# A change to a kernel

A Trainium2 kernel in Tile for eight cores. Each change is traced through the code before it is run; then its result is given, and at the end why.

## The inputs

From the reference program:

~~~python
D_MODEL = 1024
BATCH = 1
SEQ = 1024
DEPTH = 1
D_MIX = D_MODEL
SB_HEADS = 8
HEAD_DIM = 64
SB_WIDTH = SB_HEADS * HEAD_DIM
CONV_GROUPS = 8
CONV_WIDTH = D_MIX - SB_WIDTH
CONV_K = 3
SB_BLOCK = 128
N_KEYS = 128
N_EXPERTS = N_KEYS * N_KEYS
PEER_HEADS = 8
PEER_DK = 256
D_HALF = PEER_DK // 2
PEER_TOPK = 16
PEER_CHUNK = 128
EPS = 1e-6
kernel_name = "hymba_sb_conv_peer_block"
_drawn_inputs = setup_float32
def setup_float32(seed: int = 0) -> dict:
    key = jax.random.key(0)
    ks = jax.random.split(key, 14)
    f32 = jnp.float32
    nrm = lambda k, shape, s: jax.random.normal(k, shape, f32) * s
    gain = lambda k, shape: 1.0 + 0.02 * jax.random.normal(k, shape, f32)
    return {
        "x": jax.random.normal(ks[0], (BATCH, SEQ, D_MODEL), f32),
        "mix_norm_g": gain(ks[1], (DEPTH, D_MODEL)),
        "w_in": nrm(ks[2], (DEPTH, D_MODEL, 3 * SB_WIDTH + 3 * CONV_WIDTH), D_MODEL ** -0.5),
        "conv_w": nrm(ks[3], (DEPTH, CONV_K, CONV_WIDTH), 0.5),
        "conv_b": nrm(ks[4], (DEPTH, CONV_WIDTH), 0.02),
        "attn_out_g": gain(ks[5], (DEPTH, SB_WIDTH)),
        "conv_out_g": gain(ks[6], (DEPTH, CONV_WIDTH)),
        "w_out": nrm(ks[7], (DEPTH, D_MIX, D_MODEL), D_MIX ** -0.5),
        "ffn_norm_g": gain(ks[8], (DEPTH, D_MODEL)),
        "peer_wq": nrm(ks[9], (DEPTH, D_MODEL, PEER_HEADS * PEER_DK), D_MODEL ** -0.5),
        "peer_keys": nrm(ks[10], (DEPTH, 2, PEER_HEADS, N_KEYS, D_HALF), D_HALF ** -0.5),
        "peer_u": nrm(ks[11], (DEPTH, N_EXPERTS, D_MODEL), D_MODEL ** -0.5),
        "peer_v": nrm(ks[12], (DEPTH, N_EXPERTS, D_MODEL), 0.5),
        "final_norm_g": gain(ks[13], (D_MODEL,)),
    }
def setup_float32(seed=0):
    import zlib
    import numpy as np
    out = dict(_drawn_inputs(seed))
    spreads = {}
    factors = {}
    for name, (base, spread) in spreads.items():
        noise = np.random.default_rng([zlib.crc32(name.encode()), seed]).standard_normal(out[name].shape)
        drawn = base * np.exp(spread * noise) if base else spread * noise
        out[name] = __import__('jax').numpy.asarray(drawn.astype(out[name].dtype))
    for name, factor in factors.items():
        out[name] = (out[name] * factor).astype(out[name].dtype)
    return out
def setup_inputs():
    return {k: jnp.asarray(v).astype(jnp.bfloat16) for k, v in setup_float32(0).items()}
~~~

## The kernel

This version passes the check below.

~~~python
import concourse.bass as bass
from concourse import mybir
ACT = mybir.ActivationFunctionType
OP = mybir.AluOpType
BF = mybir.dt.bfloat16
F32 = mybir.dt.float32
I32 = mybir.dt.int32
AX = mybir.AxisListType
GROUPS = [list(range(8))]
def input_shard_spec():
    return {
        "peer_u": (None, ("core_a", "core_b", "hbm"), None),
        "peer_v": (None, ("core_a", "core_b", "hbm"), None),
    }
def kernel(tc, ins, outs):
    nc = tc.nc
    x_d = ins["x"][0]
    w_in_d = ins["w_in"][0]
    w_out_d = ins["w_out"][0]
    wq_d = ins["peer_wq"][0]
    keys_d = ins["peer_keys"][0]
    u_d = ins["peer_u"][0]
    v_d = ins["peer_v"][0]
    out_d = outs[0][0]
    pid = nc.sync.partition_id()
    def exchange(out_ap, in_ap, **pat):
        with tc.collective(replica_groups=GROUPS, shared_outs=[out_ap], sems=1) as cc:
            (recv,) = cc.sems
            inc = cc.remote_dma_broadcast_einops(out_ap, in_ap, remote_sem=recv, **pat)
            cc.wait_inc(recv, inc, acquire=[out_ap])
    pers_cm = tc.sbuf_pool(name="pers", bufs=1)
    pers = pers_cm.__enter__()
    ps_cm = tc.psum_pool(name="psum", bufs=1)
    ps = ps_cm.__enter__()
    def mm_tile(shape=(128, 512), dt=F32):
        return ps.tile(list(shape), dt, name="mm", tag="mm", bufs=3)
    def ut_tile(shape=(128, 8, 128), dt=BF):
        return ps.tile(list(shape), dt, name="ut", tag="ut", bufs=2)
    def av_tile(shape=(128, 512), dt=F32):
        return ps.tile(list(shape), dt, name="av", tag="av", bufs=1)
    def w_tile(shape=(128, 512), dt=F32):
        return ps.tile(list(shape), dt, name="wps", tag="wps", bufs=2)
    def after(inst, target):
        tc.add_manual_dep(inst.ins, target.ins.name, mybir.DependencyInfo(mybir.DependencyClass.Sync, mybir.DependencyReason.DATA), reason="order")
    ut_cm = tc.sbuf_pool(name="utp", bufs=1, side="right")
    utp = ut_cm.__enter__()
    wsrc = pers.tile([128, 512], BF, name="wsrc")
    nc.vector.memset(wsrc[:], 0.0)
    negones = pers.tile([128, 128], BF, name="negones")
    nc.vector.memset(negones[:], -1.0)
    df = pers.tile([128, 128], F32, name="df")
    di = ii = pers.tile([128, 128], I32, name="ii")
    nc.gpsimd.iota(di[:], [[1, 128]], base=0, channel_multiplier=-1)
    nc.vector.tensor_copy(df[:], di[:])
    ident = pers.tile([128, 128], BF, name="ident")
    nc.vector.tensor_single_scalar(ident[:], df[:], 0.0, op=OP.is_equal)
    mhalf = pers.tile([128, 1], F32, name="mhalf")
    nc.vector.memset(mhalf[:], -0.5)
    nc.gpsimd.iota(ii[:], [[1, 128]], base=0, channel_multiplier=0)
    cmask = pers.tile([128, 128], BF, name="cmask")
    negL = pers.tile([128, 128], BF, name="negL")
    half2 = pers.tile([128, 2], BF, name="half2")
    pair = pers.tile([128, 128], F32, name="pair")
    identf = pers.tile([128, 128], F32, name="identf")
    iot = pers.tile([128, 128, 16], BF, name="iot")
    sel = pers.tile([128, 4, 64], BF, name="sel")
    def consts_attention():
        nc.vector.tensor_single_scalar(cmask[:], df[:], 0.0, op=OP.is_gt)
        nc.vector.tensor_scalar(negL[:], df[:], 0.0, -1.0, op0=OP.is_le, op1=OP.mult)
        nc.vector.memset(half2[:], 0.0)
        nc.vector.memset(half2[0:64, 0:1], 1.0)
        nc.vector.memset(half2[64:128, 1:2], 1.0)
    def consts_late(tmp):
        iob = tmp.tile([128, 128], BF, name="iob")
        nc.vector.tensor_copy(iob[:], ii[:])
        nc.vector.tensor_copy(iot[:], iob[:].unsqueeze(2).to_broadcast([128, 128, 16]))
        pmi = tmp.tile([128, 64], I32, name="pmi")
        nc.gpsimd.iota(pmi[:], [[0, 64]], base=0, channel_multiplier=1)
        nc.vector.tensor_single_scalar(pmi[:], pmi[:], 15, op=OP.bitwise_and)
        pmf = tmp.tile([128, 64], F32, name="pmf")
        nc.vector.tensor_copy(pmf[:], pmi[:])
        iof = tmp.tile([128, 64], F32, name="iof")
        nc.vector.tensor_copy(iof[:], ii[:, 0:64])
        nc.vector.tensor_tensor(out=pmf[:], in0=iof[:], in1=pmf[:], op=OP.subtract)
        for pp in range(4):
            nc.vector.tensor_single_scalar(sel[:, pp, :], pmf[:], 16.0 * pp, op=OP.is_equal)
    UT = utp.tile([128, 16, 8, 128], BF, name="UT")
    xn_all = [utp.tile([128, 8, 8, 64], BF, name=f"xn_all{h}") for h in range(2)]
    xnT = [pers.tile([128, 8, 64], BF, name=f"xnT{h}") for h in range(2)]
    x1 = [pers.tile([128, 512], F32, name=f"x1_{h}") for h in range(2)]
    keysT = pers.tile([128, 16, 128], BF, name="keysT")
    fg = pers.tile([128, 512], BF, name="fg")
    gT = pers.tile([128, 24], F32, name="gT")
    cT = pers.tile([128, 4], F32, name="cT")
    def rstd(ms, scale, rows):
        t = pers.tile([128, ms.shape[1]], F32, name="rs_t", tag="rs_t", bufs=4)
        r = pers.tile([128, ms.shape[1]], F32, name="rs_r", tag="rs_r", bufs=4)
        nc.vector.tensor_scalar(t[:rows], ms, scale, 1e-6, op0=OP.mult, op1=OP.add)
        nc.gpsimd.tensor_tensor(out=r[:rows], in0=t[:rows], in1=mhalf[:rows].to_broadcast([rows, ms.shape[1]]), op=OP.pow)
        return r
    mid_cm = tc.sbuf_pool(name="mid", bufs=1)
    mid = mid_cm.__enter__()
    wq = mid.tile([128, 8, 2048], BF, name="wq", offset=0)
    wout = mid.tile([128, 8, 1024], BF, name="wout", offset=32768)
    us_cm = tc.sbuf_pool(name="ustp", bufs=1, side="right", reuse_waits="tile")
    us = us_cm.__enter__()
    fc_cm = tc.sbuf_pool(name="frontC", bufs=1)
    fc = fc_cm.__enter__()
    fa_cm = tc.sbuf_pool(name="frontA", bufs=1)
    fa = fa_cm.__enter__()
    graw = fc.tile([24, 128], BF, name="graw")
    nc.scalar.dma_start(out=graw[0:8, :], in_=ins["mix_norm_g"][0].rearrange("(r f) -> r f", r=8))
    nc.scalar.dma_start(out=graw[8:16, :], in_=ins["ffn_norm_g"][0].rearrange("(r f) -> r f", r=8))
    nc.scalar.dma_start(out=graw[16:24, 0:64], in_=ins["attn_out_g"][0].rearrange("(r f) -> r f", r=8))
    nc.scalar.dma_start(out=graw[16:24, 64:128], in_=ins["conv_out_g"][0].rearrange("(r f) -> r f", r=8))
    craw = fc.tile([4, 128], BF, name="craw")
    nc.gpsimd.memset(craw[:], 0.0)
    xt = []
    def load_x(n):
        t = mid.tile([128, 1024], BF, name=f"xt{n}", offset=2048 * n)
        nc.sync.dma_start(out=t[:], in_=x_d[n * 128:(n + 1) * 128, :])
        xt.append(t)
    wS = fa.tile([128, 8, 3, 2, 64], BF, name="wS")
    w_in_v = w_in_d.rearrange("(c p) (s f) -> p c s f", p=128, s=6)
    def load_w(s):
        nc.sync.dma_start(out=wS[:, :, s % 3, s // 3, :], in_=w_in_v[:, :, s, bass.ds(pid * 64, 64)])
    load_x(0)
    load_x(1)
    load_w(0)
    load_w(3)
    load_x(2)
    load_x(3)
    for s in (1, 4, 2, 5):
        load_w(s)
    nc.sync.dma_start(out=craw[0:3, 64:128], in_=ins["conv_w"][0][:, bass.ds(pid * 64, 64)])
    nc.sync.dma_start(out=craw[3:4, 64:128], in_=ins["conv_b"][:, bass.ds(pid * 64, 64)])
    for n in range(4, 8):
        load_x(n)
    selr = fa.tile([8, 4, 128], BF, name="selr")
    u_v = u_d.rearrange("(j e) d -> j e d", e=128)
    ust = []
    def load_u(j):
        t = us.tile([128, 1024], BF, name="ust", tag="ust", bufs=12)
        nc.sync.dma_start(out=t[:], in_=u_v[j])
        ust.append(t)
    x_own = []
    for h in range(2):
        t = fc.tile([128, 512], BF, name=f"xown{h}")
        for dh in range(2):
            nc.sync.dma_start(out=t[64 * dh:64 * dh + 64, :], in_=x_d[bass.ds(pid * 64 + 512 * h, 64), dh * 512:(dh + 1) * 512])
        x_own.append(t)
    for r0 in (0, 4):
        for part in range(2):
            nc.sync.dma_start(out=wout[64 * part:64 * part + 64, r0:r0 + 4], in_=w_out_d[512 * part + 64 * r0:512 * part + 64 * r0 + 256, :].rearrange("(r p) d -> p r d", p=64))
    for j in range(12):
        load_u(j)
    kraw = us.tile([128, 16, 128], BF, name="kraw")
    wq_v = wq_d.rearrange("(c p) n -> p c n", p=128)
    def load_wq(c, target):
        after(nc.sync.dma_start(out=wq[:, c, :], in_=wq_v[:, c, :]), target)
    def load_rest():
        for j in range(12, 16):
            load_u(j)
        for two in range(2):
            nc.sync.dma_start(out=kraw[:, two::2, :], in_=keys_d[two].rearrange("h n d -> n h d"))
        for dh in range(2):
            nc.sync.dma_start(out=fg[64 * dh:64 * dh + 64, :], in_=ins["final_norm_g"][dh * 512:(dh + 1) * 512].unsqueeze(0).to_broadcast([64, 512]))
    def ut_group(j, eng="v"):
        tp = ut_tile()
        for c in range(8):
            nc.tensor.transpose(tp[:, c, :], ust[j][:, c * 128:(c + 1) * 128], ident[:])
        if eng == "a":
            nc.scalar.copy(UT[:, j], tp[:])
        else:
            nc.vector.tensor_copy(UT[:, j], tp[:])
    def keys_group(q):
        tp = ut_tile()
        for k in range(8):
            nc.tensor.transpose(tp[:, k, :], kraw[:, q * 8 + k, :], ident[:])
        nc.vector.tensor_copy(keysT[:, q * 8:(q + 1) * 8, :], tp[:])
    ms_cm = tc.manual_schedule(engines={mybir.EngineType.PE, mybir.EngineType.DVE, mybir.EngineType.Activation})
    ms_cm.__enter__()
    def warm(n):
        wt = av_tile()
        for k in range(n):
            nc.tensor.matmul(wt[:], lhsT=negones[:], rhs=wsrc[:], start=True, stop=True)
    def gains():
        gps = ut_tile([128, 24])
        nc.tensor.transpose(gps[:], graw[:], ident[0:24, 0:24])
        nc.vector.tensor_copy(gT[:], gps[:])
    def conv_gains():
        gps = ut_tile([128, 4])
        nc.tensor.transpose(gps[:], craw[:], ident[0:4, 0:4])
        nc.vector.tensor_copy(cT[:], gps[:])
    g_mix, g_ffn, g_out = gT[:, 0:8], gT[:, 8:16], gT[:, 16:24]
    def scale_w(g):
        for c in range(8):
            w = wS[:, c, g]
            if c >= 5:
                nc.scalar.activation(w, w, ACT.Copy, scale=g_mix[:, c:c + 1])
            else:
                nc.vector.tensor_scalar(w, w, g_mix[:, c:c + 1], None, op0=OP.mult)
    xT = mid.tile([128, 8, 1024], BF, name="xT", offset=16384)
    pj = [fc.tile([128, 1024], BF, name=f"pj{g}") for g in range(3)]
    ssq = [fa.tile([128, 4], F32, name=f"ss{th}") for th in range(2)]
    rb = [fa.tile([128, 512], F32, name=f"rb{th}") for th in range(2)]
    def xtr(n, eng="v"):
        tp = ut_tile()
        for c in range(8):
            nc.tensor.transpose(tp[:, c, :], xt[n][:, c * 128:(c + 1) * 128], ident[:])
        (nc.scalar.copy if eng == "a" else nc.vector.tensor_copy)(xT[:, :, n * 128:(n + 1) * 128], tp[:])
    def sqx(n, eng="a"):
        acc = ssq[n // 4][:, n % 4:n % 4 + 1]
        if eng == "a":
            junk = fa.tile([128, 1024], BF, name="junk", tag="junk", bufs=1)
            nc.scalar.activation(junk[:], xt[n][:], ACT.Square, accum_out=acc)
        else:
            junkv = fa.tile([128, 1024], BF, name="junkv", tag="junkv", bufs=1)
            nc.vector.tensor_tensor_reduce(out=junkv[:], in0=xt[n][:], in1=xt[n][:], scale=1.0, scalar=0.0, op0=OP.mult, op1=OP.add, accum_out=acc)
    rrow = {}
    def rows_a(th):
        rrow[th] = rstd(ssq[th][:], 1.0 / 1024, 128)
    def rows_b(th):
        r = rrow[th]
        rhl = fa.tile([128, 8], BF, name="rhl", tag="rhl", bufs=2)
        nc.vector.tensor_copy(rhl[:, 0:4], r[:])
        nc.vector.tensor_tensor(out=rhl[:, 4:8], in0=r[:], in1=rhl[:, 0:4], op=OP.subtract)
        rTp = ut_tile([8, 128])
        nc.tensor.transpose(rTp[:], rhl[:], ident[:])
        rTs = fa.tile([8, 128], BF, name="rTs", tag="rTs", bufs=2)
        nc.vector.tensor_copy(rTs[:], rTp[:])
        rrow[th] = rTs
    def rows_c(th):
        rbp = w_tile()
        for k in range(4):
            nc.tensor.matmul(rbp[:, k * 128:(k + 1) * 128], lhsT=selr[:, k, :], rhs=rrow[th][:], start=True, stop=True)
        nc.scalar.copy(rb[th][:], rbp[:])
    pps = {}
    def proj_mm(th, g, hooks={}):
        sl = slice(th * 512, (th + 1) * 512)
        p = pps[th, g] = mm_tile()
        for c in range(8):
            if c in hooks:
                hooks[c](th)
            nc.tensor.matmul(p[:], lhsT=wS[:, c, g].rearrange("p a b -> p (a b)"), rhs=xT[:, c, sl], start=(c == 0), stop=(c == 7))
    def proj_ev(th, g):
        sl = slice(th * 512, (th + 1) * 512)
        p = pps[th, g]
        if g == 0:
            nc.vector.scalar_tensor_tensor(qz[0:64, sl], p[0:64], 0.125, rb[th][0:64], op0=OP.mult, op1=OP.mult)
            nc.vector.tensor_tensor(out=pj[0][64:128, sl], in0=p[64:128], in1=rb[th][64:128], op=OP.mult)
        else:
            nc.vector.tensor_tensor(out=pj[g][:, sl], in0=p[:], in1=rb[th][:], op=OP.mult)
    qz = fc.tile([128, 1024], BF, name="qz")
    nc.gpsimd.memset(qz[64:128, :], 0.0)
    vt = fc.tile([128, 8, 2, 64], BF, name="vt")
    def vtr(th):
        vps = ut_tile([128, 4, 64])
        for k in range(4):
            n = 4 * th + k
            nc.tensor.transpose(vps[:, k, :], pj[2][0:64, n * 128:(n + 1) * 128], ident[0:64, 0:64])
        nc.scalar.copy(vt[:, 4 * th:4 * th + 4], vps[:].unsqueeze(2).to_broadcast([128, 4, 2, 64]))
    consts_attention()
    nc.vector.tensor_single_scalar(identf[:], df[:], 0.0, op=OP.is_equal)
    nc.vector.tensor_copy(pair[:], identf[:])
    for po in (0, 64):
        nc.vector.tensor_copy(pair[po:po + 64, 64 - po:128 - po], identf[po:po + 64, po:po + 64])
    seltmp = fa.tile([8, 4], F32, name="seltmp")
    nc.vector.tensor_tensor(out=seltmp[:], in0=identf[0:8, 0:4], in1=identf[0:8, 4:8], op=OP.add)
    nc.vector.tensor_copy(selr[:], seltmp[:].unsqueeze(2).to_broadcast([8, 4, 128]))
    warm(8)
    xtr(0)
    sqx(0)
    xtr(1)
    sqx(1)
    gains()
    scale_w(0)
    xtr(2)
    sqx(2)
    xtr(3)
    sqx(3)
    rows_a(0)
    scale_w(1)
    proj_mm(0, 0)
    proj_mm(0, 1, {4: rows_b, 6: rows_c})
    proj_ev(0, 0)
    proj_ev(0, 1)
    xtr(4, "a")
    xtr(5, "a")
    scale_w(2)
    fb_cm = tc.sbuf_pool(name="frontB", bufs=1)
    fb = fb_cm.__enter__()
    send = fb.tile([128, 1024], BF, name="send")
    hi = slice(64, 128)
    u = fb.tile([128, 1026], BF, name="u")
    nc.vector.memset(u[hi, 0:2], 0.0)
    dg = fb.tile([128, 3, 128], BF, name="dg")
    def conv_taps():
        conv_gains()
        for k in range(3):
            nc.vector.tensor_scalar(dg[hi, k, :], ident[hi, :], cT[hi, k:k + 1], None, op0=OP.mult)
    def conv_u(h):
        a, b = 512 * h, 512 * h + 512
        nc.vector.tensor_tensor(out=u[hi, a + 2:b + 2], in0=pj[1][hi, a:b], in1=pj[2][hi, a:b], op=OP.mult)
    def conv_y(h):
        a, b = 512 * h, 512 * h + 512
        yp = w_tile()
        for k in range(3):
            nc.tensor.matmul(yp[:], lhsT=dg[hi, k, :], rhs=u[hi, a + k:b + k], start=(k == 0), stop=(k == 2))
        nc.vector.scalar_tensor_tensor(send[hi, a:b], yp[hi], cT[hi, 3:4], pj[0][hi, a:b], op0=OP.add, op1=OP.mult)
    kT = pj[1]
    sp, S = {}, {}
    def zs(h):
        nj = 4 * h + 4
        for j in reversed(range(nj)):
            c0 = max(0, 128 * j - 512 * h)
            zp = mm_tile()
            nc.tensor.matmul(zp[:, c0:512], lhsT=kT[:, j * 128:(j + 1) * 128], rhs=qz[:, 512 * h + c0:512 * h + 512], start=True, stop=True)
            s_ = fb.tile([128, 512], BF, name="sp", tag="sp", bufs=8)
            nc.scalar.activation(s_[:, c0:512], zp[:, c0:512], ACT.Softplus)
            diag = j >= 4 * h
            if diag:
                nc.vector.tensor_tensor(out=s_[:, c0:c0 + 128], in0=s_[:, c0:c0 + 128], in1=cmask[:], op=OP.mult)
            sp[h, j] = (s_, c0, diag)
            if j == nj - 1:
                S[h, j - 1] = s_
            elif j > 0:
                prev = S[h, j]
                nxt = fb.tile([128, 512], BF, name="S", tag="S", bufs=6)
                e0 = c0
                if diag:
                    e0 = c0 + 128
                    nc.vector.tensor_copy(nxt[:, c0:e0], s_[:, c0:e0])
                if e0 < 512:
                    nc.vector.tensor_tensor(out=nxt[:, e0:512], in0=prev[:, e0:512], in1=s_[:, e0:512], op=OP.add)
                S[h, j - 1] = nxt
    ats = {}
    def logits(h, j):
        s_, c0, diag = sp[h, j]
        lp = mm_tile()
        nc.tensor.matmul(lp[:, c0:512], lhsT=kT[:, j * 128:(j + 1) * 128], rhs=qz[:, 512 * h + c0:512 * h + 512], start=True, stop=False)
        if j < 4 * h + 3:
            c1 = sp[h, j + 1][1]
            nc.tensor.matmul(lp[:, c1:512], lhsT=negones[:], rhs=S[h, j][:, c1:512], start=False, stop=False)
        nc.tensor.matmul(lp[:, c0:512], lhsT=negL[:], rhs=s_[:, c0:512], start=False, stop=True)
        at = fb.tile([128, 512], BF, name="at", tag="at", bufs=3)
        nc.scalar.activation(at[:, c0:512], lp[:, c0:512], ACT.Exp)
        if diag:
            nc.vector.tensor_tensor(out=at[:, c0:c0 + 128], in0=at[:, c0:c0 + 128], in1=cmask[:], op=OP.min)
        ats[h, j] = at
    avp = {}
    def av(h, j):
        s_, c0, diag = sp[h, j]
        if j == 4 * h + 3:
            avp[h] = av_tile()
            nc.tensor.matmul(avp[h][:], lhsT=negones[:], rhs=wsrc[:], start=True, stop=False)
        nc.tensor.matmul(avp[h][:, c0:512], lhsT=vt[:, j].rearrange("p a b -> p (a b)"), rhs=ats[h, j][:, c0:512], start=False, stop=(j == 0))
    rvs = []
    def exch_o(h):
        nc.vector.tensor_copy(send[0:64, h * 512:(h + 1) * 512], avp[h][0:64])
        rv = fb.tile([128, 8, 64], BF, name="rv", tag="rv", bufs=1)
        exchange(rv[:], send[:, h * 512:(h + 1) * 512], rearrange="R p (S t) -> S p R t")
        rvs.append(rv)
    sqi = []
    def oproj(h):
        rv = rvs[h]
        rg = fb.tile([128, 8, 64], BF, name="rg", tag="rg", bufs=1)
        nc.vector.tensor_tensor(out=rg[:], in0=rv[:], in1=g_out.unsqueeze(2).to_broadcast([128, 8, 64]), op=OP.mult)
        sq = fb.tile([128, 8, 64], BF, name="sq", tag="sq", bufs=1)
        sqi.append(nc.vector.tensor_tensor(out=sq[:], in0=rv[:], in1=rv[:], op=OP.mult))
        sps = ut_tile([128, 2], F32)
        wps = [w_tile() for _ in range(2)]
        for r in range(8):
            for part in range(2):
                rows_ = slice(64 * part, 64 * part + 64)
                for dh in range(2):
                    nc.tensor.matmul(wps[part][64 * dh:64 * dh + 64, :], lhsT=rg[rows_, r, :], rhs=wout[rows_, r, dh * 512:(dh + 1) * 512], start=(r == 0), stop=(r == 7))
            if r == 1:
                for dh in range(2):
                    for r2_ in range(8):
                        nc.tensor.matmul(sps[64 * dh:64 * dh + 64], lhsT=sq[:, r2_, :], rhs=half2[:], start=(r2_ == 0), stop=(r2_ == 7))
        rr = rstd(sps[:], 1.0 / 512, 128)
        acc = x1[h]
        nc.vector.scalar_tensor_tensor(acc[:], wps[0][:], rr[:, 0:1], x_own[h][:], op0=OP.mult, op1=OP.add)
        nc.vector.scalar_tensor_tensor(acc[:], wps[1][:], rr[:, 1:2], acc[:], op0=OP.mult, op1=OP.add)
    xnf = [fb.tile([128, 512], F32, name="xnf", tag="xnf", bufs=1) for h in range(2)]
    def fnorm(h):
        acc = x1[h]
        junk2 = fb.tile([128, 512], BF, name="junk2", tag="junk2", bufs=1)
        ss2 = fb.tile([128, 1], F32, name="ss2", tag="ss2", bufs=2)
        nc.scalar.activation(junk2[:], acc[:], ACT.Square, accum_out=ss2[:])
        sp2 = ut_tile([128, 1], F32)
        nc.tensor.matmul(sp2[:], lhsT=pair[:], rhs=ss2[:], start=True, stop=True)
        r2 = rstd(sp2[:], 1.0 / 1024, 128)
        nc.vector.tensor_scalar(xnf[h][:], acc[:], r2[:, 0:1], None, op0=OP.mult)
    def xntr(h):
        tp = ut_tile([128, 4, 128], F32)
        for k in range(4):
            nc.tensor.transpose(tp[:, k, :], xnf[h][:, k * 128:(k + 1) * 128], identf[:])
        nc.vector.tensor_tensor(out=xnT[h][:].rearrange("p (dh k) t -> p k dh t", dh=2), in0=tp[:].rearrange("p k (dh t) -> p k dh t", dh=2), in1=g_ffn.rearrange("p (dh k) -> p k dh", dh=2).unsqueeze(3).to_broadcast([128, 4, 2, 64]), op=OP.mult)
        exchange(xn_all[h][:], xnT[h][:], repeat="R p c i -> S p R c i")
    zs(0)
    proj_mm(0, 2)
    conv_taps()
    proj_ev(0, 2)
    conv_u(0)
    logits(0, 3)
    logits(0, 2)
    vtr(0)
    logits(0, 1)
    logits(0, 0)
    conv_y(0)
    xtr(6)
    av(0, 3)
    av(0, 2)
    xtr(7)
    av(0, 1)
    av(0, 0)
    exch_o(0)
    for n in range(4, 8):
        sqx(n)
    rows_a(1)
    proj_mm(1, 0)
    proj_mm(1, 1)
    oproj(0)
    for c in range(4):
        load_wq(c, sqi[0])
    load_rest()
    proj_mm(1, 2, {2: rows_b, 5: rows_c})
    proj_ev(1, 0)
    proj_ev(1, 1)
    proj_ev(1, 2)
    ut_group(0)
    zs(1)
    conv_u(1)
    fnorm(0)
    ut_group(1)
    vtr(1)
    ut_group(2)
    conv_y(1)
    xntr(0)
    ut_group(3)
    ut_group(4)
    logits(1, 7)
    logits(1, 6)
    ut_group(5)
    logits(1, 5)
    av(1, 7)
    av(1, 6)
    ut_group(6)
    logits(1, 4)
    av(1, 5)
    ut_group(7)
    logits(1, 3)
    av(1, 4)
    ut_group(8)
    logits(1, 2)
    av(1, 3)
    ut_group(9)
    logits(1, 1)
    av(1, 2)
    ut_group(10)
    logits(1, 0)
    av(1, 1)
    ut_group(11)
    av(1, 0)
    exch_o(1)
    for j in range(12, 16):
        ut_group(j, "va"[j % 2])
    keys_group(0)
    keys_group(1)
    us_cm.__exit__(None, None, None)
    gp_cm = tc.sbuf_pool(name="gp", bufs=1, side="right", reuse_waits="tile")
    gp = gp_cm.__enter__()
    G = gp.tile([128, 16, 8, 128], BF, name="G")
    def up(h, j):
        p = mm_tile()
        for c in range(8):
            nc.tensor.matmul(p[:], lhsT=UT[:, j, c, :], rhs=xn_all[h][:, :, c, :], start=(c == 0), stop=(c == 7))
        nc.scalar.activation(G[:, j, 4 * h:4 * h + 4, :].rearrange("p q (r a) -> p r q a", r=8), p[:].rearrange("p (r q a) -> p r q a", r=8, q=4), ACT.Gelu_apprx_tanh)
    up(0, 0)
    oproj(1)
    for c in range(4, 8):
        load_wq(c, sqi[1])
    up(0, 1)
    fnorm(1)
    up(0, 2)
    xntr(1)
    consts_late(fa)
    up(0, 3)
    up(0, 4)
    fb_cm.__exit__(None, None, None)
    fa_cm.__exit__(None, None, None)
    fc_cm.__exit__(None, None, None)
    gq_cm = tc.sbuf_pool(name="gq", bufs=1, side="right", reuse_waits="tile")
    gq = gq_cm.__enter__()
    qTt = gq.tile([128, 16, 128], BF, name="qTt")
    sc = gq.tile([128, 16, 128], F32, name="sc")
    sci = sc[:].bitcast(I32)
    def qproj(g):
        p = w_tile([128, 4, 128])
        for k in range(4):
            hc = g * 4 + k
            for h in range(2):
                for c in range(8):
                    nc.tensor.matmul(p[:, k, h * 64:(h + 1) * 64], lhsT=wq[:, c, hc * 128:(hc + 1) * 128], rhs=xnT[h][:, c, :], start=(c == 0), stop=(c == 7))
        nc.vector.tensor_copy(qTt[:, g * 4:(g + 1) * 4, :], p[:])
    def scores(g):
        p = ut_tile([128, 4, 128], F32)
        for k in range(4):
            hc = g * 4 + k
            nc.tensor.matmul(p[:, k, :], lhsT=qTt[:, hc, :], rhs=keysT[:, hc, :], start=True, stop=True)
        nc.vector.scalar_tensor_tensor(sci[:, g * 4:(g + 1) * 4, :], p[:].bitcast(I32), -128, ii[:].unsqueeze(1).to_broadcast([128, 4, 128]), op0=OP.bitwise_and, op1=OP.bitwise_or)
    qproj(0)
    for g in range(1, 4):
        qproj(g)
        scores(g - 1)
    up(0, 5)
    scores(3)
    ms_cm.__exit__(None, None, None)
    mid_cm.__exit__(None, None, None)
    late_cm = tc.sbuf_pool(name="late", bufs=1, reuse_waits="tile")
    late = late_cm.__enter__()
    V = late.tile([128, 16, 1024], BF, name="V")
    v_v = v_d.rearrange("(j e) d -> e j d", e=128)
    for j in range(0, 16, 4):
        nc.sync.dma_start(out=V[:, j:j + 4, :], in_=v_v[:, j:j + 4, :])
    wrt = [late.tile([128, 8, 16, 32], BF, name="wr", tag="wr", bufs=2) for _ in range(4)]
    rt_cm = tc.sbuf_pool(name="routing", bufs=1, reuse_waits="tile")
    rtp_ = rt_cm.__enter__()
    ws = [rtp_.tile([128, 128, 32], BF, name="ws", tag="ws", bufs=2) for _ in range(4)]
    vals = rtp_.tile([128, 16, 16], F32, name="vals")
    for hc in range(16):
        nc.vector.max(out=vals[:, hc, 0:8], in_=sc[:, hc, :])
        nc.vector.match_replace(out=sc[:, hc, :], in_to_replace=vals[:, hc, 0:8], in_values=sc[:, hc, :], imm_value=-3.0e38)
        nc.vector.max(out=vals[:, hc, 8:16], in_=sc[:, hc, :])
    vv = vals[:].rearrange("p (h two) k -> p h two k", two=2)
    vi = rtp_.tile([128, 16, 16], I32, name="vi")
    nc.vector.tensor_single_scalar(vi[:], vals[:].bitcast(I32), 127, op=OP.bitwise_and)
    viv = vi[:].rearrange("p (h two) k -> p h two k", two=2)
    i1s = rtp_.tile([128, 8, 16], I32, name="i1s")
    nc.vector.tensor_single_scalar(i1s[:], viv[:, :, 0, :], 7, op=OP.logical_shift_left)
    cand = rtp_.tile([128, 8, 16, 16], F32, name="cand")
    ci2 = sc[:].rearrange("p x n -> p (x n)").bitcast(I32)
    ci4 = ci2.rearrange("p (h a b) -> p h a b", h=8, a=16)
    off = rtp_.tile([128, 16], F32, name="off")
    nc.vector.tensor_copy(off[:], vals[:, :, 3])
    vo = rtp_.tile([128, 16, 16], F32, name="vo")
    nc.vector.tensor_tensor(out=vo[:], in0=vals[:], in1=off[:].unsqueeze(2).to_broadcast([128, 16, 16]), op=OP.subtract)
    vov = vo[:].rearrange("p (h two) k -> p h two k", two=2)
    nc.vector.tensor_single_scalar(vov[:, :, 0, :], vov[:, :, 0, :], 1.0 / 64, op=OP.add)
    B4 = [128, 8, 16, 16]
    nc.vector.tensor_tensor(out=cand[:], in0=vov[:, :, 0, :].unsqueeze(3).to_broadcast(B4), in1=vov[:, :, 1, :].unsqueeze(2).to_broadcast(B4), op=OP.add)
    nc.vector.tensor_tensor(out=ci4, in0=i1s[:].unsqueeze(3).to_broadcast(B4), in1=viv[:, :, 1, :].unsqueeze(2).to_broadcast(B4), op=OP.bitwise_or)
    cf = cand[:].rearrange("p h a b -> p (h a b)").bitcast(I32)
    nc.vector.scalar_tensor_tensor(cf, cf, -16384, ci2, op0=OP.bitwise_and, op1=OP.bitwise_or)
    best = rtp_.tile([128, 8, 16], F32, name="best")
    for hh in range(8):
        cv = cand[:, hh].rearrange("p a b -> p (a b)")
        nc.vector.max(out=best[:, hh, 0:8], in_=cv)
        nc.vector.match_replace(out=cv, in_to_replace=best[:, hh, 0:8], in_values=cv, imm_value=-3.0e38)
        nc.vector.max(out=best[:, hh, 8:16], in_=cv)
    bi = best[:].bitcast(I32)
    r1i = rtp_.tile([128, 128], I32, name="r1i")
    r2i = rtp_.tile([128, 128], I32, name="r2i")
    bif = bi.rearrange("p h k -> p (h k)")
    nc.vector.tensor_scalar(r1i[:], bif, 7, 127, op0=OP.logical_shift_right, op1=OP.bitwise_and)
    nc.vector.tensor_single_scalar(r2i[:], bif, 127, op=OP.bitwise_and)
    rt = rtp_.tile([128, 3, 128], BF, name="rt")
    nc.vector.tensor_copy(rt[:, 0, :], r1i[:])
    nc.vector.tensor_copy(rt[:, 1, :], r2i[:])
    ex = rtp_.tile([128, 8, 16], F32, name="ex")
    nc.vector.tensor_tensor(out=ex[:], in0=best[:], in1=best[:, :, 0:1].to_broadcast([128, 8, 16]), op=OP.subtract)
    th_ = rtp_.tile([128, 8, 16], F32, name="th_")
    nc.scalar.activation(th_[:], ex[:], ACT.Tanh, scale=0.5)
    nc.vector.tensor_scalar(ex[:], th_[:], -1.0, 1.0, op0=OP.mult, op1=OP.add)
    nc.vector.reciprocal(ex[:], ex[:])
    nc.vector.scalar_tensor_tensor(ex[:], th_[:], 1.0, ex[:], op0=OP.add, op1=OP.mult)
    sm = rtp_.tile([128, 8], F32, name="sm")
    nc.vector.tensor_reduce(out=sm[:], in_=ex[:], axis=AX.X, op=OP.add)
    nc.vector.reciprocal(sm[:], sm[:])
    nc.vector.tensor_tensor(out=rt[:, 2, :].rearrange("p (h k) -> p h k", h=8), in0=ex[:], in1=sm[:].unsqueeze(2).to_broadcast([128, 8, 16]), op=OP.mult)
    rtp = ut_tile([128, 3, 128])
    for k in range(3):
        nc.tensor.transpose(rtp[:, k, :], rt[:, k, :], ident[:])
    rT = rtp_.tile([128, 3, 128], BF, name="rT")
    nc.vector.tensor_copy(rT[:], rtp[:])
    wr = []
    for q in range(4):
        for t16 in range(2):
            o2 = rtp_.tile([128, 128, 16], BF, name="o2", tag="o2", bufs=2)
            o1 = rtp_.tile([128, 128, 16], BF, name="o1", tag="o1", bufs=2)
            tsl = slice(q * 32 + t16 * 16, q * 32 + t16 * 16 + 16)
            col = lambda k: rT[:, k, tsl].unsqueeze(1).to_broadcast([128, 128, 16])
            nc.vector.tensor_tensor(out=o2[:], in0=iot[:], in1=col(1), op=OP.is_equal)
            nc.vector.tensor_tensor(out=o1[:], in0=iot[:], in1=col(0), op=OP.is_equal)
            nc.vector.tensor_tensor(out=o1[:], in0=o1[:], in1=col(2), op=OP.mult)
            for t4 in range(4):
                wp = w_tile([128, 4, 128])
                for k in range(4):
                    nc.tensor.matmul(wp[:, k, :], lhsT=o2[:, :, t4 * 4 + k], rhs=o1[:, :, t4 * 4 + k], start=True, stop=True)
                tb = t16 * 16 + t4 * 4
                nc.scalar.copy(ws[q][:, :, tb:tb + 4].rearrange("p i t -> p t i"), wp[:])
        wrq = wrt[q]
        exchange(wrq[:].rearrange("p r j t -> p r (j t)"), ws[q][:].rearrange("p (s j) t -> p s (j t)", s=8), rearrange="R p S x -> S p R x")
        wr.append(wrq)
    rt_cm.__exit__(None, None, None)
    for h in range(2):
        for j in range(16):
            if h or j > 5:
                up(h, j)
    tail_cm = tc.sbuf_pool(name="tail", bufs=1, reuse_waits="tile")
    tail = tail_cm.__enter__()
    for h in range(2):
        F = av_tile()
        for pp in range(4):
            pc = h * 4 + pp
            q, o = pc // 2, (pc % 2) * 16
            g3 = G[:, :, pc, :].rearrange("p j (r a) -> p j r a", r=8)
            nc.vector.tensor_tensor(out=g3, in0=g3, in1=wr[q][:, :, :, o:o + 16].rearrange("p r j a -> p j r a"), op=OP.mult)
            pb = tail.tile([128, 1024], BF, name="pb", tag="pb", bufs=2)
            for dh in range(2):
                dp = mm_tile()
                for j in range(16):
                    nc.tensor.matmul(dp[:], lhsT=G[:, j, pc, :], rhs=V[:, j, dh * 512:(dh + 1) * 512], start=(j == 0), stop=(j == 15))
                if dh == 0:
                    nc.scalar.copy(pb[:, 0:512], dp[:])
                else:
                    nc.vector.tensor_copy(pb[:, 512:1024], dp[:])
            rp = tail.tile([128, 1024], BF, name="rp", tag="rp", bufs=2)
            exchange(rp[:], pb[:], rearrange="R (S a) d -> S (R a) d")
            for dh in range(2):
                nc.tensor.matmul(F[64 * dh:64 * dh + 64, :], lhsT=sel[:, pp, :], rhs=rp[:, dh * 512:(dh + 1) * 512], start=(pp == 0), stop=(pp == 3))
        nc.vector.tensor_tensor(out=x1[h][:], in0=F[:], in1=x1[h][:], op=OP.add)
        junk3 = tail.tile([128, 512], BF, name="junk3", tag="junk3", bufs=2)
        ss3 = tail.tile([128, 1], F32, name="ss3", tag="ss3", bufs=2)
        nc.scalar.activation(junk3[:], x1[h][:], ACT.Square, accum_out=ss3[:])
        sp3 = ut_tile([128, 1], F32)
        nc.tensor.matmul(sp3[:], lhsT=pair[:], rhs=ss3[:], start=True, stop=True)
        r3 = rstd(sp3[:], 1.0 / 1024, 128)
        ob = tail.tile([128, 512], BF, name="ob", tag="ob", bufs=2)
        nc.vector.scalar_tensor_tensor(ob[:], x1[h][:], r3[:, 0:1], fg[:], op0=OP.mult, op1=OP.mult)
        og = tail.tile([128, 8, 512], BF, name="og", tag="og", bufs=2)
        exchange(og[:], ob[:], repeat="R p d -> S p R d")
        for dh in range(2):
            nc.sync.dma_start(out=out_d[h * 512:(h + 1) * 512, dh * 512:(dh + 1) * 512].rearrange("(r i) d -> i r d", r=8), in_=og[64 * dh:64 * dh + 64])
    tail_cm.__exit__(None, None, None)
    late_cm.__exit__(None, None, None)
    gq_cm.__exit__(None, None, None)
    gp_cm.__exit__(None, None, None)
    ut_cm.__exit__(None, None, None)
    ps_cm.__exit__(None, None, None)
    pers_cm.__exit__(None, None, None)
~~~

## The check

Each version is built for the chip and then run in the instruction-level simulator with its race detector on. The run must end, and the outputs must be finite and agree with the reference within bounds. A version can fail by a data race, a semaphore race, a deadlock, NaN or inf, wrong values, a read of memory that it has not written, or a refusal by the build. The simulator fills memory that was never written with NaN and refuses most reads of bytes that still belong to an earlier tile. Tile gives a tile its slot at its first write; tiles of one tag take their slots in the order in which the code first writes them, while other ready work may be reordered; a deadlock over slots is found when the kernel is built.

## Change 1, to the kernel above

~~~diff
--- before.py
+++ after.py
@@ -100,7 +100,7 @@
         return r
     mid_cm = tc.sbuf_pool(name="mid", bufs=1)
     mid = mid_cm.__enter__()
-    wq = mid.tile([128, 8, 2048], BF, name="wq", offset=0)
+    wq = [mid.tile([128, 4, 2048], BF, name=f"wq{k}", offset=16384 * k) for k in range(2)]
     wout = mid.tile([128, 8, 1024], BF, name="wout", offset=32768)
     us_cm = tc.sbuf_pool(name="ustp", bufs=1, side="right", reuse_waits="tile")
     us = us_cm.__enter__()
@@ -157,7 +157,7 @@
     kraw = us.tile([128, 16, 128], BF, name="kraw")
     wq_v = wq_d.rearrange("(c p) n -> p c n", p=128)
     def load_wq(c, target):
-        after(nc.sync.dma_start(out=wq[:, c, :], in_=wq_v[:, c, :]), target)
+        after(nc.sync.dma_start(out=wq[c // 4][:, c % 4, :], in_=wq_v[:, c, :]), target)
     def load_rest():
         for j in range(12, 16):
             load_u(j)
@@ -281,13 +281,6 @@
     sqx(3)
     rows_a(0)
     scale_w(1)
-    proj_mm(0, 0)
-    proj_mm(0, 1, {4: rows_b, 6: rows_c})
-    proj_ev(0, 0)
-    proj_ev(0, 1)
-    xtr(4, "a")
-    xtr(5, "a")
-    scale_w(2)
     fb_cm = tc.sbuf_pool(name="frontB", bufs=1)
     fb = fb_cm.__enter__()
     send = fb.tile([128, 1024], BF, name="send")
@@ -310,10 +303,12 @@
         nc.vector.scalar_tensor_tensor(send[hi, a:b], yp[hi], cT[hi, 3:4], pj[0][hi, a:b], op0=OP.add, op1=OP.mult)
     kT = pj[1]
     sp, S = {}, {}
-    def zs(h):
+    def zs(h, fill={}):
         nj = 4 * h + 4
         for j in reversed(range(nj)):
             c0 = max(0, 128 * j - 512 * h)
+            if j in fill:
+                ut_group(fill[j])
             zp = mm_tile()
             nc.tensor.matmul(zp[:, c0:512], lhsT=kT[:, j * 128:(j + 1) * 128], rhs=qz[:, 512 * h + c0:512 * h + 512], start=True, stop=True)
             s_ = fb.tile([128, 512], BF, name="sp", tag="sp", bufs=8)
@@ -343,7 +338,7 @@
             c1 = sp[h, j + 1][1]
             nc.tensor.matmul(lp[:, c1:512], lhsT=negones[:], rhs=S[h, j][:, c1:512], start=False, stop=False)
         nc.tensor.matmul(lp[:, c0:512], lhsT=negL[:], rhs=s_[:, c0:512], start=False, stop=True)
-        at = fb.tile([128, 512], BF, name="at", tag="at", bufs=3)
+        at = fb.tile([128, 512], BF, name="at", tag="at", bufs=4)
         nc.scalar.activation(at[:, c0:512], lp[:, c0:512], ACT.Exp)
         if diag:
             nc.vector.tensor_tensor(out=at[:, c0:c0 + 128], in0=at[:, c0:c0 + 128], in1=cmask[:], op=OP.min)
@@ -399,74 +394,83 @@
             nc.tensor.transpose(tp[:, k, :], xnf[h][:, k * 128:(k + 1) * 128], identf[:])
         nc.vector.tensor_tensor(out=xnT[h][:].rearrange("p (dh k) t -> p k dh t", dh=2), in0=tp[:].rearrange("p k (dh t) -> p k dh t", dh=2), in1=g_ffn.rearrange("p (dh k) -> p k dh", dh=2).unsqueeze(3).to_broadcast([128, 4, 2, 64]), op=OP.mult)
         exchange(xn_all[h][:], xnT[h][:], repeat="R p c i -> S p R c i")
+    proj_mm(0, 0)
+    def rows_b0(th):
+        rows_b(th)
+        scale_w(2)
+    proj_mm(0, 1, {4: rows_b0, 6: rows_c, 7: lambda th: conv_taps()})
+    proj_ev(0, 0)
+    proj_ev(0, 1)
+    xtr(4)
+    xtr(5)
     zs(0)
+    logits(0, 3)
+    logits(0, 2)
     proj_mm(0, 2)
-    conv_taps()
     proj_ev(0, 2)
     conv_u(0)
-    logits(0, 3)
-    logits(0, 2)
-    vtr(0)
     logits(0, 1)
     logits(0, 0)
+    vtr(0)
+    xtr(6)
     conv_y(0)
-    xtr(6)
     av(0, 3)
     av(0, 2)
-    xtr(7)
     av(0, 1)
     av(0, 0)
     exch_o(0)
+    xtr(7)
     for n in range(4, 8):
         sqx(n)
     rows_a(1)
     proj_mm(1, 0)
     proj_mm(1, 1)
+    rows_b(1)
+    ut_group(0)
+    rows_c(1)
+    proj_ev(1, 0)
     oproj(0)
     for c in range(4):
         load_wq(c, sqi[0])
     load_rest()
-    proj_mm(1, 2, {2: rows_b, 5: rows_c})
-    proj_ev(1, 0)
+    proj_mm(1, 2)
     proj_ev(1, 1)
+    ut_group(1)
+    fnorm(0)
+    ut_group(2)
+    zs(1, {6: 3, 4: 4, 2: 5})
     proj_ev(1, 2)
-    ut_group(0)
-    zs(1)
+    xntr(0)
     conv_u(1)
-    fnorm(0)
-    ut_group(1)
     vtr(1)
-    ut_group(2)
+    ut_group(6)
     conv_y(1)
-    xntr(0)
-    ut_group(3)
-    ut_group(4)
     logits(1, 7)
     logits(1, 6)
-    ut_group(5)
+    ut_group(7)
     logits(1, 5)
     av(1, 7)
     av(1, 6)
-    ut_group(6)
+    ut_group(8)
     logits(1, 4)
     av(1, 5)
-    ut_group(7)
+    ut_group(9)
     logits(1, 3)
     av(1, 4)
-    ut_group(8)
+    ut_group(10)
     logits(1, 2)
     av(1, 3)
-    ut_group(9)
+    ut_group(11)
     logits(1, 1)
     av(1, 2)
-    ut_group(10)
+    ut_group(12)
     logits(1, 0)
     av(1, 1)
-    ut_group(11)
+    ut_group(13)
     av(1, 0)
     exch_o(1)
-    for j in range(12, 16):
-        ut_group(j, "va"[j % 2])
+    ut_group(14)
+    ut_group(15, "a")
     keys_group(0)
     keys_group(1)
     us_cm.__exit__(None, None, None)
@@ -503,7 +507,7 @@
             hc = g * 4 + k
             for h in range(2):
                 for c in range(8):
-                    nc.tensor.matmul(p[:, k, h * 64:(h + 1) * 64], lhsT=wq[:, c, hc * 128:(hc + 1) * 128], rhs=xnT[h][:, c, :], start=(c == 0), stop=(c == 7))
+                    nc.tensor.matmul(p[:, k, h * 64:(h + 1) * 64], lhsT=wq[c // 4][:, c % 4, hc * 128:(hc + 1) * 128], rhs=xnT[h][:, c, :], start=(c == 0), stop=(c == 7))
         nc.vector.tensor_copy(qTt[:, g * 4:(g + 1) * 4, :], p[:])
     def scores(g):
         p = ut_tile([128, 4, 128], F32)
~~~

### Trace

1. Hunks in order.
   - `wq` becomes two [128,4,2048] BF tiles at offsets 0 and 16384 of `mid`.
   - `load_wq` and `qproj` index `wq[c // 4][:, c % 4, ...]`.
   - Pool `fb` opens before the first projections.
   - `zs` gains `fill`, which calls `ut_group`. Tag "at" goes from 3 to 4 buffers.
   - The first half moves `scale_w(2)` and `conv_taps` into hooks of `proj_mm(0, 1)`. `xtr(4)` and `xtr(5)` now evacuate on Vector, and `proj_mm(0, 2)`, `vtr(0)`, `xtr(6)` and `xtr(7)` move.
   - The second half moves `rows_b(1)`, `rows_c(1)` and `fnorm(0)` earlier and `proj_ev(1, 2)` after `zs(1)`. It renumbers the `ut_group` calls.

2. `wq` bytes. Each half is 4·2048·2 = 16384 bytes. Half 0 covers 0..16383, the eight `xt` tiles at 2048·n. Half 1 covers 16384..32767, exactly `xT`; `wout` starts at 32768. Half 0 is first written by `load_wq(0)` after `oproj(0)`; the `xt` readers (`xtr(7)`, `sqx(4..7)`) stand earlier in the code. Half 1 is first written by `load_wq(4)` after `oproj(1)`; the last `xT` reader, `proj_mm(1, 2)`, is far earlier. For c=0, 3, 4, 7 the indices are (0,0), (0,3), (1,0), (1,3) in both writer and reader. Every byte that `qproj` reads is loaded.

3. Names and pools. `fb` opens before the first `rows_b(0)`, so `rhl` and `rTs` get their first `fa` tiles while `fb` is open. Is that refused? `consts_late(fa)` asks `fa` for `iob`, `pmi`, `pmf` and `iof` with `fb` still open, both before and after the change, so the allocator serves that pattern. `conv_taps` uses `dg` and `cT`, and `rows_b0` uses `scale_w`; all are defined before `proj_mm(0, 1)`.

4. Space. The tightest moment is `G` with `fb` open.
   - `pers`, with 32-byte padding: 20416. `utp`: 32768+16384 = 49152. `mid`: 49152. `G`: 32768.
   - `fc`: 256+256+2048+6144+2048+2048 = 12800.
   - `fa`: 6144+1024+64+4096+2048+64+512+32+1024 = 15008.
   - `fb`, with four "at": 2048+2080+768+8192+6144+4096+3072+2048+1024+64 = 29536.
   - The sum is 208832. The Trainium skill's SBUF page gives about 208 KiB usable, so about 4,000 bytes remain.

5. First half, PE order: `proj_mm(0,1)` c=0..3, the `rhl` transpose, c=4 and 5, four `selr` matmuls, c=6, the `craw` transpose, c=7. The side outputs go to tags "ut" and "wps", so the open accumulation keeps its own "mm" bank. The PSUM page of the Trainium skill says a first matmul clears written bits only in its own bank and quadrants, so the sum survives.
   Vector order: `rhl`, `rTs`, five `scale_w(2)` pieces, `cT`, `dg`, then `proj_ev(0, 0)`. Scalar order: three `scale_w(2)` pieces, then the `rb[0]` copy. The weights for g=2 come from `load_w(2)` and `load_w(5)`, which wait on no compute. No engine's head waits for something behind it.

6. `zs(0)` reads `kT` and `qz` columns 0..511, written by `proj_ev(0, 1)` and `proj_ev(0, 0)`, with `qz[64:128]` zeroed. `logits(0, 3)` and `logits(0, 2)` need no g=2 data. `proj_ev(0, 2)` fills `pj[2]` before `conv_u(0)` and `vtr(0)`. `dg` exists before `conv_y(0)`, and `u[hi, 0:2]` is memset.

7. "at" slots. Four Exp results precede `av(0, 3)`, and the Scalar copy of `vtr(0)` now follows the fourth Exp. With three buffers the fourth Exp would wait for `av(0, 3)`, which needs `vt` from behind that Exp. `bufs=4` removes this wait. In h=1 three are outstanding at `av(1, 7)`, then one is taken for each released.

8. "sp" and "S". `zs(0)` takes 4 sp and 2 S; `zs(1)` takes 8 and 6. Tiles beyond 8 and 6 reuse h=0 tiles whose readers, `logits(0, *)`, are earlier in the code. These waits point backward.

9. "mm" in the second half. `proj_mm(1,0)` and `(1,1)` hold two slots until `proj_ev(1, 0)` and `proj_ev(1, 1)`. `proj_mm(1, 2)` takes a third, released only by `proj_ev(1, 2)`, now after all eight `zp` tiles. Can `zs(1)` stall?
   - j=7 and j=6 take the two free slots. j=5 needs one back, and the Softplus of j=7 gives it. j=4 takes j=6's, and so on to j=0.
   - If slots were handed out in strict rotation, a `zp` tile would wait for p(1,2). Its release on Vector stands behind the `S` adds, which need later Softplus results; that would be a cycle.
   - Tile takes slots from a pool of free ones, so a held tile costs one slot rather than blocking the turn. Two circulating slots suffice, since each Softplus depends only on its own matmul. This closes on that allocation rule, and remains the place of most doubt.

10. Data for `zs(1)`: it needs `qz` and `kT` columns 512..1023 from `proj_ev(1, 0)` and `proj_ev(1, 1)`, both earlier and both after `rows_c(1)` writes `rb[1]`. `pj[2]` is not read there. `conv_u(1)`, `vtr(1)` and `conv_y(1)` all follow `proj_ev(1, 2)`.

11. `rows_b(1)` follows `rows_a(1)`, whose inputs are `sqx(4..7)`. `proj_mm(1, 0)` needs `xT` columns 512..1023, complete after `xtr(7)`. `fnorm(0)` reads `x1[0]` after `oproj(0)`; `xnf[0]` lives until `xntr(0)`, and `fnorm(1)` comes much later.

12. `ut_group` numbers: 0; 1; 2; then `fill` {6:3, 4:4, 2:5} at j=6, 4, 2; then 6..13; then 14 and 15. All sixteen occur once. Loads 12..15 need `ust` slots released by groups 0..3, which do not depend on them. `load_rest` appends those tiles before group 12 is traced. Each "ut" tile is evacuated by code right behind its fill; the one held longer, `sps` in `oproj`, is read by `rstd` before the next "ut" request.

13. Exchanges keep the order `exch_o(0)`, `xntr(0)`, `exch_o(1)`, `xntr(1)` on every core. `send` for h=0 has both halves written, by `conv_y(0)` and by the copy in `exch_o(0)`.

14. Weighing. No changed read lacks a writer, indices agree, space fits by about 4 KiB, and the new orders have no cycle. The riskiest new access is `zp` in `zs(1)` while p(1,2) is held; "mm" with `bufs=3` and free-slot allocation closes it. The remaining danger is a slot deadlock at build if allocation rotated. The forecast is a pass.

Verdict before the run: it passes the check (chance of passing: 77 in 100).

### Result

The version passed the check.

## Why change 1 passed

A near version deadlocked:

~~~text
concourse.bass_interp.DeadlockException: Deadlock detected!
Tile at_462 (needed by I-463, InstActivation from kernel.py::342) is waiting for a slot of tag 'at' (without tag= or offset=, a tile's tag is its name) of pool 'frontB' (bufs=3); all of that tag's slots are held by at_430, at_437, at_455.
Tile ust_629 (needed by I-630, InstDMACopy from kernel.py::144) is waiting for a slot of tag 'ust' (without tag= or offset=, a tile's tag is its name) of pool 'ustp' (bufs=12); all of that tag's slots are held by ust_194, ust_196, ust_198, ust_200, ust_202, ust_204, ust_206, ust_208, ust_210, ust_212, ust_214, ust_216.
[cut]
~~~

From that version to this one:

~~~diff
--- before.py
+++ after.py
@@ -339,5 +339,5 @@
             nc.tensor.matmul(lp[:, c1:512], lhsT=negones[:], rhs=S[h, j][:, c1:512], start=False, stop=False)
         nc.tensor.matmul(lp[:, c0:512], lhsT=negL[:], rhs=s_[:, c0:512], start=False, stop=True)
-        at = fb.tile([128, 512], BF, name="at", tag="at", bufs=3)
+        at = fb.tile([128, 512], BF, name="at", tag="at", bufs=4)
         nc.scalar.activation(at[:, c0:512], lp[:, c0:512], ACT.Exp)
         if diag:
~~~

The easiest place to break was the "at" ring in the first half. The change moves `vtr(0)` behind `logits(0, 0)`, so four Exp results are written before `av(0, 3)` frees the first. `tc.manual_schedule(...)` lists `Activation`, so Scalar keeps the written order: the `nc.scalar.copy(vt[...])` of `vtr(0)` stands behind the fourth Exp. `av(0, 3)` reads `vt`. With `bufs=4`, the fourth Exp gets a slot, the copy runs, and the `av` calls release the ring.

The near version has the same order with `bufs=3`. Its message says `at_462`, needed by I-463, an `InstActivation`, waits while `at_430`, `at_437` and `at_455` hold all three slots. By write order these are `logits(0, 3)`, `logits(0, 2)` and `logits(0, 1)`, and `at_462` is `logits(0, 0)`. The cycle runs from the Exp to `av(0, 3)`, to `vt`, to the copy behind that same Exp. The `ust_629` line is likely a consequence: it waits for `ut_group(0)`, which comes later in the code than the blocked Exp.

Before the change three buffers sufficed because `vtr(0)` stood ahead of `logits(0, 1)`. The deciding rule, slots in write order against a fixed engine order, comes from the code and the message. The deadlock arose while building, so nothing reached a chip.

The trace in hindsight. Step 7 decided it: "With three buffers the fourth Exp would wait for `av(0, 3)`" is what the near version's message shows. One clause there is false: "then one is taken for each released". `av(1, 7)` and `av(1, 6)` release two before `logits(1, 4)` takes one; from `av(1, 5)` to `logits(1, 0)` it is one for one, and `av(1, 1)` and `av(1, 0)` then only release. This leaves more room, so nothing breaks.

Recounting confirms the 208832-byte sum with about 4,000 left, the sp and S counts, and the `ut_group` numbers. Step 4 is false in calling that the tightest moment, and so is the margin of about 4 KiB in step 14: by the same count `pers`, `utp`, `G`, `gq` (12288), `late` (49152) and `routing` (48736) later sum to 212512, which leaves about 300. The change does not touch that stage, so the verdict stands.

Step 9 leaned on free-slot allocation and step 14 ranked `zp` as riskiest; the pass settles both that doubt and the space doubt of step 4, yet the near run shows `at` as the demonstrated risk.

To carry over. When a reorder moves the producer of an operand (here the `vt` copy) behind more writes of a tag on the same manually ordered engine, and the first consumer that frees one of those tiles needs that operand, count how many tiles of that tag are written ahead of the producer, and compare the count with `bufs`.
